# A change to a kernel

A Trainium2 kernel in raw Bass. Each change is traced through the code before it is run; then its result is given, and at the end why.

## The inputs

From the reference program:

~~~python
D_MODEL = 1024
BATCH = 1
SEQ = 256
DEPTH = 2
CTX_LEN = 256
GRID_W = 64
Q_BLOCK = 128
ROPE_THETA = 10000.0
EPS = 1e-6
MLA_HEADS = 6
MLA_Q_RANK = 256
MLA_KV_RANK = 128
MLA_NOPE = 64
MLA_ROPE = 32
MLA_V = 64
MLA_WIDTH = MLA_HEADS * MLA_V
GQA_HEADS = 6
GQA_KV_HEADS = 2
GQA_HEAD_DIM = 64
GQA_WIDTH = GQA_HEADS * GQA_HEAD_DIM
CONV_CH = 256
CONV_K = 31
MIX_WIDTH = MLA_WIDTH + GQA_WIDTH + CONV_CH
L_MLA_KV = 0
L_MLA_KR = L_MLA_KV + MLA_KV_RANK
L_GQA_K = L_MLA_KR + MLA_ROPE
L_GQA_V = L_GQA_K + GQA_KV_HEADS * GQA_HEAD_DIM
KV_COLS = L_GQA_V + GQA_KV_HEADS * GQA_HEAD_DIM
OFF_MLA_Q = 0
OFF_KV = OFF_MLA_Q + MLA_Q_RANK
OFF_GQA_Q = OFF_KV + KV_COLS
OFF_CONV = OFF_GQA_Q + GQA_WIDTH
OFF_GATE = OFF_CONV + 2 * CONV_CH
IN_COLS = OFF_GATE + MIX_WIDTH
N_MIXERS = 3
DA_HEADS = 8
DA_HEAD_DIM = 64
DA_V_DIM = 2 * DA_HEAD_DIM
ROPE_F = DA_HEAD_DIM // 4
FN_GROUPS = 8
FN_GROUP_DIM = D_MODEL // FN_GROUPS
HY_ORDER = 2
HY_EMB = 33
HY_BANDS = (HY_EMB - 1) // 2
def setup_inputs(seed=0):
    out = dict(first_inputs(seed))
    for name, value in second_inputs(seed + 1).items():
        if name != "x":
            out[name + "_2"] = value
    return out
def setup_inputs(seed=0):
    import zlib
    import numpy as np
    out = dict(_drawn_inputs(seed))
    spreads = {}
    factors = {'ctx': 3.001,
     'norm_w': 5.288,
     'b_mod': 4.539,
     'mla_q_norm': 7.526,
     'mla_kv_norm': 8.0,
     'gqa_q_norm': 8.0,
     'gqa_k_norm': 8.0,
     'conv_dw_b': 8.0,
     'conv_ln_w': 8.0,
     'conv_ln_b': 8.0,
     'conv_pw_b': 8.0,
     'norm1_g_2': 8.0,
     'norm2_g_2': 3.69,
     'attn_lq1_2': 5.543,
     'attn_lk1_2': 8.0,
     'attn_subln_g_2': 8.0,
     'fnet_b_o_2': 7.095,
     'final_g_2': 2.839}
    for name, (base, spread) in spreads.items():
        noise = np.random.default_rng([zlib.crc32(name.encode()), seed]).standard_normal(out[name].shape)
        drawn = base * np.exp(spread * noise) if base else spread * noise
        out[name] = __import__('jax').numpy.asarray(drawn.astype(out[name].dtype))
    for name, factor in factors.items():
        out[name] = (out[name] * factor).astype(out[name].dtype)
    return out
~~~

## The kernel

This version passes the check below. Parts that the changes do not touch are left out, as marked.

~~~python
from contextlib import ExitStack
import math
import numpy as np
import concourse.bass as bass
from concourse import mybir
F32 = mybir.dt.float32
F32R = mybir.dt.float32r
I32 = mybir.dt.int32
U32 = mybir.dt.uint32
ALU = mybir.AluOpType
ACT = mybir.ActivationFunctionType
AX_X = mybir.AxisListType.X
P = 128
D = 1024
KT = D // P
LAT = 256
TOK = 512
EPS = 1e-6
GRID_W = 64
THETA = 10000.0
MLA_HEADS, NOPE, ROPE, MLA_V, Q_RANK = 6, 64, 32, 64, 256
QK = NOPE + ROPE
GQA_D = 64
CONV_CH, CONV_K = 256, 31
PAD = CONV_K // 2
ROW = LAT + 2 * PAD
C_Q, C_KV, C_KR, C_GK, C_GV, C_GQ, C_CONV, C_GATE, C_END = 0, 256, 384, 416, 544, 672, 1056, 1568, 2592
UQ_COLS, UKV_COLS = MLA_HEADS * QK, MLA_HEADS * (NOPE + MLA_V)
DA_HEADS = 8
D_FF = 3584
FF_TILES = D_FF // P
EXPERTS = 8
SLOTS = 128
OVER = 3
FAR = 4096.0
LAM_INIT = 0.8 - 0.6 * math.exp(0.0)
SLOT = 4096
RING = 4
MOE_RING = 7
HALF = SLOT // 2
HI_RING = 3
DVE_SHARE = 1664
FF_CHUNKS = D_FF // 512
R_NORM, R_N1, R_N2, R_FB, R_FINAL, R_FINAL2, R_C, R_BMOD, R_ADA, R_ALL = 0, 2, 4, 6, 7, 8, 9, 13, 19, 31
S_MQ, S_MKV, S_GQ, S_GK, S_DWB, S_LNW, S_LNB, S_PWB, S_SUB, S_ALL = 0, 4, 6, 8, 10, 14, 18, 22, 26, 27
T_ID, T_ONES, T_BONES, T_ROT, T_ROT32 = 0, 128, 256, 384, 512
T_COS, T_SIN, T_COS32, T_SIN32 = 544, 800, 1056, 1312
T_DFT, T_DFTC, T_DFTS, T_IOTA, T_UPPER, T_SEL, T_PART, T_RED, T_ALL = 1568, 1824, 2336, 2848, 3104, 3232, 3234, 3235, 3240
# ... lines 49 to 54 left out
    def rotation(n, half):
        r = np.zeros((n, n), np.float32)
        for m in range(n):
            if m % (2 * half) < half:
                r[m + half, m] = -1.0
            else:
                r[m - half, m] = 1.0
        return r
    def angles(n, half):
        tok = np.arange(LAT)
        freqs = (np.float32(THETA) ** (-np.arange(half, dtype=np.float32) / np.float32(half))).astype(np.float32)
        m = np.arange(n)
        pos = np.where((m // (2 * half) % 2 == 0)[:, None], (tok // GRID_W)[None, :], (tok % GRID_W)[None, :])
        ang = pos.astype(np.float32) * freqs[m % half][:, None]
        return np.cos(ang.astype(np.float64)), np.sin(ang.astype(np.float64))
# ... lines 70 to 92 left out
    def __init__(self):
        self.g = 0
    def next(self):
        b, n = self.g % 8, self.g // 8
        self.g += 1
        return b, n
    def skip(self, n):
        self.g += n
def weight_chunks(a):
    def cols(w, c0, c1):
        return [(w[:, c0:c1].rearrange("(k p) n -> p k n", p=P), c1 - c0, 0)]
    def mods(m):
        w = (a["w_mod"][0], a["w_mod"][1], a["ada_w_2"][0], a["ada_w_2"][1])[m]
        return [(f"mod{m}.{c}", cols(w, 512 * c, 512 * c + 512)) for c in range(w.shape[1] // 512)]
    def layer(l):
        w = a["w_in"][l]
        small = [(a["mla_w_uq"][l].rearrange("(k p) n -> p k n", p=P), UQ_COLS, 0),
                 (a["mla_w_ukv"][l].rearrange("(k p) n -> p k n", p=P), UKV_COLS, 2 * UQ_COLS)]
        inner = [("in.q", cols(w, C_Q, C_GK)), ("in.kv", cols(w, C_GK, C_GQ)), ("in.gq", cols(w, C_GQ, C_CONV)),
                 ("in.conv", cols(w, C_CONV, C_GATE)), ("in.g0", cols(w, C_GATE, C_GATE + 512)),
                 ("in.g1", cols(w, C_GATE + 512, C_END)), ("small", small)]
        return inner, [("pw", cols(a["conv_pw_w"][l], 0, CONV_CH))] + [(f"out{c}", cols(a["w_out"][l], 512 * c, 512 * c + 512)) for c in range(2)]
# ... lines 115 to 127 left out
def build(nc, a, table, out, dumps=None):
# ... lines 129 to 137 left out
    with ExitStack() as ctx:
        def sb(name, shape, dt=F32):
            return ctx.enter_context(nc.sbuf_tensor(name, shape, dt))
        def sem(name):
            return ctx.enter_context(nc.semaphore(name))
        S_SCRATCH = 21400
        with ExitStack() as under:
            ring, H, modrow, scratch = [under.enter_context(nc.sbuf_tensor(name, shape, F32)) for name, shape in (
# ... lines 146 to 148 left out
        X = sb("X", [P, KT, TOK])
        tab = sb("tab", [P, T_ALL])
        vec = sb("vec", [P, KT, 32])
        svec = sb("svec", [P, 32])
        taps = sb("taps", [P, 2, 2 * CONV_K])
# ... lines 154 to 167 left out
        def view(off, *shape, memory=scratch):
            n = int(np.prod(shape))
            assert off + n <= S_SCRATCH, (off, shape)
            v = memory[:, off:off + n]
            if len(shape) == 2:
                return v.rearrange("p (a b) -> p a b", a=shape[0])
            if len(shape) == 3:
                return v.rearrange("p (a b c) -> p a b c", a=shape[0], b=shape[1])
            return v
# ... lines 177 to 180 left out
        QM = view(0, MLA_HEADS, TOK)
        KM = view(3072, MLA_HEADS, TOK)
        QG = view(6144, 3, TOK)
        KG = view(7680, 2, TOK)
        VM = view(8704, 4, MLA_HEADS * MLA_V)
        VG = view(10240, 4, P)
        GATE = view(10752, KT, TOK)
        SQ = view(10752, 7, TOK)
        UP = view(14848, 2, 2, ROW)
        UP_FLAT = view(14848, 4 * ROW)
        CONV = view(15992, 2, TOK)
        PR = view(17016, 2, 2, TOK)
        PT = view(19064, 2, 4, LAT)
        CQ = view(17016, 2, TOK)
        CKV = view(18040, TOK)
        KR = view(18552, TOK)
        SIG = view(19064, TOK)
        ROTS = view(19576, TOK)
# ... lines 199 to 205 left out
        HID = view(0, FF_TILES, LAT)
        SI2 = view(FF_TILES * LAT, 2, LAT)
        FG = view(12288, KT, 2, LAT)
        M0 = (MOE_RING - RING) * SLOT
        H2T = view(M0, 2, D)
        HE = view(M0 + 2048, KT, SLOTS, memory=scratch_r)
        HE_LO = modrow_r[:, :, :]
        PICK = view(M0 + 3072, 2, 2, P)
        PGT = view(M0 + 3584, LAT)
        SIL = cond[:, :, :, :].rearrange("p a b c -> p (a b c)")
        HIDDEN = view(M0 + 3840, 512)
        HT = view(M0 + 4352, 2, 4, SLOTS, memory=scratch_r)
        HT_LO = view(M0 + 5376, 2, 4, SLOTS, memory=scratch_r)
        YS = view(M0 + 2048, D)
        HI_PARTS = [H_r[:, 0:HALF], H_r[:, HALF:2 * HALF], view(M0 + 6400, HALF, memory=scratch_r)]
        R0 = M0 + 6400 + HALF
        LG = view(R0, 2, 8)
        MX = view(R0 + 16, 2, 8)
        IXF = view(R0 + 48, 2, 8)
        OH1 = view(R0 + 64, 2, 8)
        OH2 = view(R0 + 80, 2, 8)
        MASK = view(R0 + 96, 2, 8)
        GW = view(R0 + 112, 2, 8)
        DIF = view(R0 + 128, 2)
        EXD = view(R0 + 130, 2)
        G1 = view(R0 + 132, 2)
        G2 = view(R0 + 134, 2)
        POSM = view(R0 + 136, 2, 8)
        NMSK = view(R0 + 152, 2, 8)
        OVR = view(R0 + 168, 1)
        RNK = view(R0 + 169, 1)
        SELR = view(R0 + 170, 3)
        LISTF = view(R0 + 173, 32)
        IXU = sb("IXU", [P, 2, 8], U32)
        LIST = sb("LIST", [1, 32], I32)
        bank = [ctx.enter_context(nc.psum_tensor(f"bank{b}", [P, 512], F32)) for b in range(8)]
# ... lines 242 to 261 left out
        dve_chain = sem("dve_chain")
        pool_chain = sem("pool_chain")
        cond_ready = sem("cond_ready")
        squares_ready = sem("squares_ready")
        seed_ready = sem("seed_ready")
        root_ready = sem("root_ready")
        scaled_ready = sem("scaled_ready")
        h_ready = sem("h_ready")
        rope_ready = sem("rope_ready")
        keys_ready = sem("keys_ready")
        max_ready = sem("max_ready")
        prob_ready = sem("prob_ready")
        conv_ready = sem("conv_ready")
        conv_sq = sem("conv_sq")
        conv_act = sem("conv_act")
        lam_in = sem("lam_in")
        diff_ready = sem("diff_ready")
        expdiff_ready = sem("expdiff_ready")
        mask_ready = sem("mask_ready")
        sel_ready = sem("sel_ready")
        list_ready = sem("list_ready")
        pick_ready = sem("pick_ready")
        hi_ready = sem("hi_ready")
        lo_ready = sem("lo_ready")
        lo_rest_ready = sem("lo_rest_ready")
# ... lines 287 to 292 left out
        block = ctx.enter_context(nc.Block())
        def queries(l):
            return TOK if l == 0 else LAT
        def streams(n):
            return [(s, s * LAT, (s + 1) * LAT) for s in range(n // LAT)]
        FILL = [[(1, c) for c in range(6)] + [(2, c) for c in range(6)], [(2, c) for c in range(6, 12)],
                [(3, c) for c in range(12)]]
        def attention_steps(units, fill):
            gap, sent = units // len(fill), 0
            for u in range(units + 2):
                if u < units:
                    yield "scores", u
                if 1 <= u <= units:
                    yield "scale", u - 1
                if u >= 2:
                    yield "values", u - 2
                if u % gap == 0 and sent < len(fill):
                    if sent:
                        yield "mod second", fill[sent - 1]
                    yield "mod first", fill[sent]
                    sent += 1
            assert sent == len(fill)
            yield "mod second", fill[-1]
        def unit1(l, u):
            per = 4 if l == 0 else 2
            stream = u % per // 2
            return u // per, stream, u % 2, (TOK, LAT)[stream]
        def norm_params(i):
            return [(TOK, 0, 1, 0, R_NORM), (TOK, 1, 1, 0, R_NORM + 1), (LAT, None, None, None, R_FINAL),
                    (TOK, 2, 1, 0, R_N1), (LAT, 2, 4, 3, R_N2), (LAT, 3, 1, 0, R_N1 + 1),
                    (LAT, 3, 4, 3, R_N2 + 1), (LAT, None, None, None, R_FINAL2)][i]
        def squares(i):
            return view(10752 if i < 5 else 12288, KT, TOK)
        def layer_specs(l):
            nq = queries(l)
            return [([SQ[:, 0, 0:nq], SQ[:, 1, 0:nq]], 1, 1, nq), ([SQ[:, 2, :]], 2, 1, TOK),
                    ([SQ[:, 3, :]], 3, 2, TOK)] + [([SQ[:, 4 + j, 0:nq]], 3, 2, nq) for j in range(3)]
        def conv_specs(l):
            return [([PR[:, 0, c, 0:queries(l)] for c in range(2)], 1, 1, queries(l))]
        DA_SPECS = [([Q2[:, h, 0:LAT]], 2, 1, LAT) for h in range(DA_HEADS)]
        def spec_columns(specs):
            at, c = [], 0
            for _, _, nb, n in specs:
                at.append(c)
                c += nb * (n // P)
            return at, c
        def moe_order():
            order = []
            for i in range(FF_CHUNKS):
                order.append(("w1", i))
                order.append(("w3", i))
                if i:
                    order.append(("w2", i - 1))
            return order + [("w2", FF_CHUNKS - 1)]
        def moe_source(kind, e, i):
            w = a[f"moe_{kind}_2"][0]
            if kind == "w2":
                return w[bass.ds(e, 1), 512 * i:512 * i + 512, :].rearrange("e (k p) n -> p (e k) n", p=P)
            return w[bass.ds(e, 1), :, 512 * i:512 * i + 512].rearrange("e (k p) n -> p (e k) n", p=P)
        def moe_slot(s, kind):
            v = ring[:, s * SLOT:(s + 1) * SLOT] if s < RING else scratch[:, (s - RING) * SLOT:(s - RING + 1) * SLOT]
            return v.rearrange("p (k n) -> p k n", k=4 if kind == "w2" else KT)
        def half_chunks():
            return [(2 * c + half, c, kind, i, half) for c, (kind, i) in enumerate(moe_order()) for half in range(2)]
        HALVES = 2 * len(moe_order())
        assert HALVES % HI_RING == 0 and len(moe_order()) % MOE_RING == 0
        def half_slot(h, in_ring, in_scratch):
            s, off = h // 2 % MOE_RING, h % 2 * HALF
            memory, s = (in_ring, s) if s < RING else (in_scratch, s - RING)
            return memory[:, s * SLOT + off:s * SLOT + off + HALF]
        def raw_half(h):
            return half_slot(h, ring, scratch)
        def low_half(h):
            return half_slot(h, ring_r, scratch_r)
# ... lines 367 to 385 left out
        OUT = view(M0, 2, D)
        def row(v):
            return v.rearrange("(a d) -> a d", a=1)
        small_loads = [(rows[r:r + src.shape[0], :], src) for r, src in (
# ... lines 390 to 393 left out
            (R_ADA, a["ada_b_2"].rearrange("l (r d) -> (l r) d", d=D)))]
        small_loads += [(srows[r:r + src.shape[0], :], src) for r, src in (
            (S_MQ, a["mla_q_norm"].rearrange("l (r d) -> (l r) d", d=P)), (S_MKV, a["mla_kv_norm"]),
            (S_DWB, a["conv_dw_b"].rearrange("l (r d) -> (l r) d", d=P)),
            (S_LNW, a["conv_ln_w"].rearrange("l (r d) -> (l r) d", d=P)),
            (S_LNB, a["conv_ln_b"].rearrange("l (r d) -> (l r) d", d=P)),
            (S_PWB, a["conv_pw_b"].rearrange("l (r d) -> (l r) d", d=P)),
            (S_SUB, a["attn_subln_g_2"]))]
        for c in (0, 64):
            small_loads.append((srows[S_GQ:S_GQ + 2, c:c + 64], a["gqa_q_norm"]))
            small_loads.append((srows[S_GK:S_GK + 2, c:c + 64], a["gqa_k_norm"]))
        small_loads.append((dwrows[0:2 * CONV_K, :], a["conv_dw_w"].rearrange("l k c -> (l k) c")))
        small_loads.append((router[:, :, :], a["moe_router_2"][0].rearrange("(k p) e -> p k e", p=P)))
        small_loads += [(lqk[:, i:i + 1], a[name].rearrange("a d -> d a"))
                        for i, name in enumerate(("attn_lq1_2", "attn_lk1_2", "attn_lq2_2", "attn_lk2_2"))]
        VECTORS_IN = 16 * len(small_loads)
        @block.sync
        def _(sp):
            sp.dma_start(xin[:, 0:2, :], a["x"][0].rearrange("(t p) d -> p t d", p=P)).then_inc(x_landed, 16)
            sp.dma_start(xin[:, 2:4, :], a["ctx"][0].rearrange("(t p) d -> p t d", p=P)).then_inc(x_landed, 16)
            for i, (_, parts) in enumerate(chunks):
                s = i % RING
                if i >= RING:
                    sp.wait_ge(weights_used[s], i // RING)
                for src, width, off in parts:
                    k = src.shape[1]
                    dst = ring[:, s * SLOT + off:s * SLOT + off + k * width].rearrange("p (k n) -> p k n", k=k)
                    sp.dma_start(dst, src).then_inc(weights_landed[s], 16)
            def pass_loads(e, it):
                for c, (kind, i) in enumerate(moe_order()):
                    s = c % MOE_RING
                    sp.wait_ge(weights_used[s], it * 3 + (used_base[s] + c // MOE_RING))
                    sp.dma_start(moe_slot(s, kind), moe_source(kind, e, i)).then_inc(weights_landed[s], 16)
            with sp.Fori(0, EXPERTS) as e:
                pass_loads(e, e)
            sp.wait_ge(list_ready, 1)
            extra = sp.value_load(LIST[0:1, 12:13], min_val=0, max_val=OVER)
            with sp.If(extra > 0):
                with sp.Fori(0, extra) as r:
                    expert = sp.value_load(LIST[0:1, bass.ds(r + EXPERTS, 1)], min_val=0, max_val=EXPERTS - 1)
                    pass_loads(expert, r + EXPERTS)
                sp.nop()
        turn_log = {}
        @block.gpsimd
        def _(pool):
            nc.gpsimd.memset(UP_FLAT, 0.0).then_inc(pads_clear, 1)
            for l in range(2):
                pool.wait_ge(rope_ready, 8 * l + 4)
                for h in range(MLA_HEADS):
                    last = nc.gpsimd.tensor_copy(KM[64:96, h, :], KR[64:96, :])
                last.then_inc(keys_ready, 1)
            pool.wait_ge(list_ready, 1)
            passes = pool.value_load(LIST[0:1, 11:12], min_val=EXPERTS, max_val=EXPERTS + OVER)
            with pool.Fori(0, passes) as j:
                for h in range(HALVES):
                    pool.wait_ge(hi_ready, j * HALVES + (h + 1))
                    own = slice(DVE_SHARE, HALF)
                    nc.gpsimd.tensor_tensor(low_half(h)[:, own], raw_half(h)[:, own],
                                            HI_PARTS[h % HI_RING][:, own].bitcast(F32), ALU.subtract).then_inc(lo_rest_ready, 1)
        @block.tensor
        def _(pe):
            t = Turns()
            taken_chunks = [0]
            release = []
            counts = {"h": 0, "squares": 0, "roots": 0}
            def product(out_, w, x_, first, last):
                m = nc.tensor.matmul(out_, w, x_, start=first, stop=last)
                if release and not last:
                    m.then_inc(release.pop(0), 1)
                return m
            def start():
                b, n = t.next()
                if n:
                    pe.wait_ge(bank_taken[b], n)
                return b, n
            def group(parts, out_of):
                b, _ = start()
                for i, (w, x_) in enumerate(parts):
                    m = product(out_of(bank[b]), w, x_, i == 0, i == len(parts) - 1)
                m.then_inc(bank_ready[b], 1)
            def chunk(name, k=KT, width=512, off=0):
                i = taken_chunks[0]
                assert chunks[i][0] == name, (chunks[i][0], name)
                taken_chunks[0] += 1
                pe.wait_ge(weights_landed[i % RING], landed_at[i])
                s0 = (i % RING) * SLOT
                return i % RING, ring[:, s0:s0 + k * width].rearrange("p (k n) -> p k n", k=k)
            def transposes(parts):
                b, _ = start()
                for dst, src, n in parts(bank[b]):
                    m = nc.tensor.transpose(dst, src, ident[0:n, 0:n])
                m.then_inc(bank_ready[b], 1)
            def mod_first(m, c):
                s, w = chunk(f"mod{m}.{c}")
                b, _ = start()
                for r in range(2):
                    for q in range(4):
                        last = product(bank[b][32 * q:32 * q + 32, :], cond[:, m // 2, 2 * q + r, :],
                                       w[:, 2 * q + r, :], r == 0, r == 1)
                last.then_inc(bank_ready[b], 1)
                release.append(weights_used[s])
                return b, t.g // 8 - (1 if t.g % 8 == 0 else 0)
# ... lines 496 to 510 left out
            def norm(i):
                n_tok, m = norm_params(i)[:2]
                banks = [start()[0] for _ in range(n_tok // P)]
                for k in range(KT):
                    counts["squares"] += 1
                    pe.wait_ge(squares_ready, counts["squares"])
                    for tt, b in enumerate(banks):
                        last = product(bank[b][:, 0:1], squares(i)[:, k, P * tt:P * tt + P],
                                       tab[:, T_RED:T_RED + 1], k == 0, k == KT - 1)
                        if k == KT - 1:
                            last.then_inc(bank_ready[b], 1)
                spread_roots([(None, 0, 1, n_tok)])
            def spread_roots(specs):
                counts["roots"] += 1
                pe.wait_ge(root_ready, counts["roots"])
                for c0, (_, _, nb, n) in zip(spec_columns(specs)[0], specs):
                    b, _ = start()
                    for tt in range(n // P):
                        for h in range(nb):
                            c, m = c0 + nb * tt + h, P // nb
                            last = nc.tensor.matmul(bank[b][m * h:m * h + m, P * tt:P * tt + P],
                                                    root[:, 3, c:c + 1].broadcast_to([P, m]), ident,
                                                    start=True, stop=True)
                    last.then_inc(bank_ready[b], 1)
            def sums_of_squares(specs):
                b, _ = start()
                for c0, (tiles, red, nb, n) in zip(spec_columns(specs)[0], specs):
                    for tt in range(n // P):
                        for k, sq in enumerate(tiles):
                            last = product(bank[b][:, c0 + nb * tt:c0 + nb * tt + nb], sq[:, P * tt:P * tt + P],
                                           tab[:, T_RED + red:T_RED + red + nb], k == 0, k == len(tiles) - 1)
                last.then_inc(bank_ready[b], 1)
            def h_tiles():
                counts["h"] += KT
                pe.wait_ge(h_ready, counts["h"])
            def columns(w, c0, width, rhs, out_of=None):
                group([(w[:, k, c0:c0 + width], rhs(k)) for k in range(w.shape[1])],
                      out_of or (lambda bk: bk[0:width, 0:rhs(0).shape[-1]]))
            def layer1(l):
                nq = queries(l)
                def hq(k):
                    return H[:, k, 0:nq]
                def hall(k):
                    return H[:, k, :]
# ... lines 555 to 620 left out
                pe.wait_ge(rope_ready, 8 * (l + 1))
                pe.wait_ge(keys_ready, l + 1)
                g = up_turns[-1] + 1
                pe.wait_ge(bank_taken[g % 8], g // 8 + 1)
                pe.wait_ge(bank_taken[v_turn % 8], v_turn // 8 + 1)
                for what, u in attention_steps((24, 12)[l], FILL[l]):
                    if what.startswith("mod"):
                        mod_pair(what, u)
                        continue
                    if what == "scale":
                        continue
                    pair, stream, qt, keys = unit1(l, u)
                    q0, k0 = LAT * stream + P * qt, TOK - keys
                    if what == "scores":
                        for i in range(2):
                            b, _ = start()
                            h = 2 * pair + i
                            if pair < 3:
                                m = product(bank[b][:, 0:keys], QM[0:QK, h, q0:q0 + P], KM[0:QK, h, k0:TOK], True, True)
                            else:
                                h -= MLA_HEADS
                                r = slice(64 * i, 64 * i + 64)
                                m = product(bank[b][:, 0:keys], QG[r, pair - 3, q0:q0 + P],
                                            KG[r, 0 if h // 3 == i else 1, k0:TOK], True, True)
                            m.then_inc(bank_ready[b], 1)
                    else:
# ... lines 647 to 653 left out
                        if qt == 1:
# ... lines 655 to 657 left out
                            for k in range(nk):
                                kt = k0 // P + k
                                for i in range(2):
                                    h = 2 * pair + i
                                    if pair < 3:
                                        v = VM[:, kt, MLA_V * h:MLA_V * h + MLA_V]
                                    else:
                                        kv = (h - MLA_HEADS) // 3
                                        v = VG[:, kt, GQA_D * kv:GQA_D * kv + GQA_D]
                                    last = product(bank[b][64 * i:64 * i + 64, 0:LAT], v, PT[:, i, k, :],
                                                   k == 0, k == nk - 1)
                            last.then_inc(bank_ready[b], 1)
                pe.wait_ge(conv_ready, l + 1)
                group([(ones, CONV[:, c, 0:nq]) for c in range(2)], lambda bk: bk[:, 0:nq])
                pe.wait_ge(conv_sq, l + 1)
                sums_of_squares(conv_specs(l))
                spread_roots(conv_specs(l))
                pe.wait_ge(conv_act, l + 1)
                s, pw = chunk("pw", k=2, width=CONV_CH)
                for c in range(2):
                    group([(pw[:, j, P * c:P * c + P], CONV[:, j, 0:nq]) for j in range(2)], lambda bk: bk[:, 0:nq])
                g = t.g - 1
                release.append(weights_used[s])
                pe_mix_wait = (g % 8, g // 8 + 1)
                for c in range(2):
# ... lines 683 to 688 left out
            def sq_wait(l, back):
                for g in range(t.g - 4 - 9, t.g - 4):
                    pe.wait_ge(bank_taken[g % 8], g // 8 + 1)
# ... lines 692 to 843 left out
                def split_half(kind_, i_):
                    h, _, kind, i, _ = next(halves)
                    assert (kind, i) == (kind_, i_)
                    pe.wait_ge(lo_ready, j * HALVES + (h + 1))
                    pe.wait_ge(lo_rest_ready, j * HALVES + (h + 1))
                    k = 2 if kind == "w2" else 4
                    return [x_.rearrange("p (k n) -> p k n", k=k) for x_ in (HI_PARTS[h % HI_RING], low_half(h))]
                def split_product(out_, w, x_, first, last):
                    product(out_, w[0], x_[0], first, False)
                    product(out_, w[0], x_[1], False, False)
                    return product(out_, w[1], x_[0], False, last)
                def up(b, kind, i):
                    for half in range(2):
                        w = split_half(kind, i)
                        for k in range(4):
                            kk = 4 * half + k
                            last = split_product(bank[b][:, :], [x_[:, kk, :] for x_ in (HE, HE_LO)],
                                                 [x_[:, k, :] for x_ in w], kk == 0, kk == KT - 1)
                        release.append(hi_used)
                    release.append(weights_used[at[kind, i] % MOE_RING])
                    last.then_inc(pass_ready[b], 1)
# ... lines 865 to 935 left out
        def _(act):
            t = Turns()
            chained = [0]
            counts = {"scaled": 0}
            def link(ins):
                chained[0] += 1
                ins.then_inc(act_chain, 1)
                act.wait_ge(act_chain, chained[0])
            act.dma_start(tab[:, :], table).then_inc(table_landed, 16)
            for dst, src in small_loads:
                act.dma_start(dst, src).then_inc(vectors_landed, 16)
            def take(func, dst, src, b, n, **kw):
                act.wait_ge(bank_ready[b], n + 1)
                nc.scalar.activation(dst, src, func, **kw).then_inc(bank_taken[b], 1)
            def copy_and_square(dst, dsq, src, b, n):
                act.wait_ge(bank_ready[b], n + 1)
                nc.scalar.activation(dst, src, ACT.Copy)
                nc.scalar.activation(dsq, src, ACT.Square).then_inc(bank_taken[b], 1)
            def mod_step(what, mc):
                b, n = t.next()
                if what == "mod first":
                    take(ACT.Copy, modrow[:, mc[1] % 2, :], bank[b][:, :], b, n)
            def seed(columns):
                b, n = (t.g - 1) % 8, (t.g - 1) // 8
                act.wait_ge(bank_taken[b], n + 1)
                link(nc.scalar.activation(root[:, 1, 0:columns], root[:, 0, 0:columns], ACT.Ln))
                nc.scalar.activation(root[:, 1, 0:columns], root[:, 1, 0:columns], ACT.Exp, scale=-0.5)\
                    .then_inc(seed_ready, 1)
            def norm(i, written):
                n_tok, m, _, shift, _ = norm_params(i)
                for k in range(KT):
                    if written:
                        act.wait_ge(bank_taken[written[k][0]], written[k][1] + 1)
                    nc.scalar.activation(squares(i)[:, k, 0:n_tok], X[:, k, 0:n_tok], ACT.Square).then_inc(squares_ready, 1)
                t.skip(n_tok // P)
# ... lines 971 to 984 left out
            def x_tiles():
                return [t.next() for _ in range(KT)]
# ... lines 987 to 1020 left out
                def exps(u, turns):
                    _, _, _, keys = unit1(l, u)
                    act.wait_ge(max_ready, 24 * l + u + 1)
                    for i, (b, n) in enumerate(turns):
                        nc.scalar.activation(PR[:, u % 2, i, 0:keys], bank[b][:, 0:keys], ACT.Exp,
                                             scale=QK ** -0.5 if unit1(l, u)[0] < 3 else GQA_D ** -0.5,
                                             bias=nbias[:, u % 2, i:i + 1], accum_out=rsum[:, u % 2, i:i + 1])\
                            .then_inc(bank_taken[b], 1)
# ... lines 1029 to 1099 left out
            def exps2(u, turns):
                act.wait_ge(max_ready, 36 + u + 1)
                for i, (b, n) in enumerate(turns):
                    nc.scalar.activation(PR2[:, u % 2, i, :], bank[b][:, :], ACT.Exp, scale=GQA_D ** -0.5,
                                         bias=nbias[:, u % 2, i:i + 1], accum_out=rsum[:, u % 2, i:i + 1])\
                        .then_inc(bank_taken[b], 1)
# ... lines 1106 to 1191 left out
        def _(dve):
# ... lines 1193 to 1196 left out
            mod_last = {}
            def link(ins):
                chained[0] += 1
                ins.then_inc(dve_chain, 1)
                dve.wait_ge(dve_chain, chained[0])
            def ready():
                b, n = t.next()
                dve.wait_ge(bank_ready[b], n + 1)
                return b, n
            def written(b, n):
                dve.wait_ge(bank_taken[b], n + 1)
            def bcast(x_, shape, axis):
                return x_.unsqueeze(axis).broadcast_to(shape)
            def mod_step(what, mc):
                if what == "mod first":
                    t.skip(1)
                    return
                m, c = mc
                b, n = ready()
                part, k0 = c // 2, 4 * (c % 2)
                r = R_BMOD + 3 * m + part if m < 2 else R_ADA + 6 * (m - 2) + part
                v.tensor_tensor(mod[m][:, 4 * c:4 * c + 4, :], bank[b][:, 0:8].rearrange("p (k s) -> p k s", k=4),
                                bcast(vec[:, k0:k0 + 4, r], [P, 4, 2], 2), ALU.add).then_inc(bank_taken[b], 1)
                mod_last[m] = (b, n)
            def squares_in(columns, per_bank):
                for c in range(0, columns, per_bank):
                    b, n = ready()
                    v.tensor_scalar(root[:, 0, c:c + per_bank], bank[b][:, 0:per_bank], EPS, None, ALU.add)\
                        .then_inc(bank_taken[b], 1)
                written(b, n)
            def newton(columns):
                m, y, p_, r = (root[:, i, 0:columns] for i in range(4))
                counts["roots"] += 1
                dve.wait_ge(seed_ready, counts["roots"])
                link(v.tensor_tensor(p_, y, y, ALU.mult))
                link(v.tensor_tensor(p_, p_, m, ALU.mult))
                link(v.tensor_scalar(p_, p_, -0.5, 1.5, ALU.mult, ALU.add))
                v.tensor_tensor(r, y, p_, ALU.mult).then_inc(root_ready, 1)
            def norm(i, x_written):
# ... lines 1236 to 1246 left out
                for k in range(KT):
# ... lines 1248 to 1254 left out
                    if k == KT - 1:
                        last.then_inc(bank_taken[rb], 1)
                    elif m is not None:
                        last.then_inc(scaled_ready, 1)
                    elif i == 7:
                        last.then_inc(final_scaled, 1)
            def residual(m, part, n_tok, x_written):
                turns = []
                for k in range(KT):
                    b, n = ready()
                    if x_written:
                        written(*x_written[k])
                    for s, t0, t1 in streams(n_tok):
                        last = v.scalar_tensor_tensor(X[:, k, t0:t1], bank[b][:, t0:t1],
                                                      mod[m][:, KT * part + k, s:s + 1], X[:, k, t0:t1],
                                                      ALU.mult, ALU.add)
                    last.then_inc(bank_taken[b], 1)
                    turns.append((b, n))
                return turns
            def rotate(x_, rotated, c_, s_, tmp_, b):
                if counts["rope"]:
                    dve.wait_ge(rope_ready, counts["rope"])
                counts["rope"] += 1
                v.tensor_tensor(tmp_, rotated, s_, ALU.mult).then_inc(bank_taken[b], 1)
                link(v.tensor_tensor(x_, x_, c_, ALU.mult))
                return v.tensor_tensor(x_, x_, tmp_, ALU.add)
            def row_max(u, turns, keys, scale):
                for i, (b, n) in enumerate(turns):
                    dve.wait_ge(bank_ready[b], n + 1)
                    last = v.tensor_reduce(nmax[:, u % 2, i:i + 1], bank[b][:, 0:keys], AX_X, ALU.max, negate=True)
                link(last)
                v.tensor_scalar(nbias[:, u % 2, :], nmax[:, u % 2, :], scale, None, ALU.mult).then_inc(max_ready, 1)
            def layer1(l, x_written):
                nq = queries(l)
                ns = nq // LAT
                t.skip(9)
                for c in range(2):
                    gb, gn = t.next()
                    b, n = ready()
                    dve.wait_ge(bank_taken[gb], gn + 1)
                    if c == 0:
                        dve.wait_ge(pads_clear, 1)
                    v.tensor_tensor(UP[:, c, 0:ns, PAD:PAD + LAT],
                                    bank[b][:, 0:nq].rearrange("p (s t) -> p s t", s=ns),
                                    SIG[:, 0:nq].rearrange("p (s t) -> p s t", s=ns), ALU.mult)\
                        .then_inc(bank_taken[b], 1)
                glu = (b, n)
                columns = spec_columns(layer_specs(l))[1]
                squares_in(columns, columns)
                newton(columns)
                t.skip(4)
                b, n = ready()
                for j in range(2):
                    last = v.scalar_tensor_tensor(CQ[:, j, 0:nq], CQ[:, j, 0:nq],
                                                  svec[:, S_MQ + 2 * l + j:S_MQ + 2 * l + j + 1], bank[b][:, 0:nq],
                                                  ALU.mult, ALU.mult)
                last.then_inc(bank_taken[b], 1)
                for x_, r, w in [(CKV, S_MKV, TOK), (KG[:, 0, :], S_GK, TOK)] \
                        + [(QG[:, j, 0:nq], S_GQ, nq) for j in range(3)]:
                    b, n = ready()
                    v.scalar_tensor_tensor(x_, x_, svec[:, r + l:r + l + 1], bank[b][:, 0:w],
                                           ALU.mult, ALU.mult).then_inc(bank_taken[b], 1)
                t.skip(4 + 2 * MLA_HEADS)
# ... lines 1318 to 1324 left out
                           bcast(cos32, r32, 1), bcast(sin32, r32, 1),
                           ROTS[64:96, :].rearrange("p (h q) -> p h q", h=2), b).then_inc(rope_ready, 1)
                b, n = ready()
                rotate(KR[64:96, 0:LAT], bank[b][64:96, 0:LAT], cos32, sin32, ROTS[64:96, 0:LAT], b)\
                    .then_inc(rope_ready, 1)
                b, n = ready()
                link(rotate(KG[:, 0, 0:LAT], bank[b][:, 0:LAT], cos, sin, ROTS[:, 0:LAT], b))
                v.tensor_copy(KG[0:64, 1, :], KG[64:128, 0, :])
                v.tensor_copy(KG[64:128, 1, :], KG[0:64, 0, :]).then_inc(rope_ready, 1)
                for j in range(3):
                    b, n = ready()
                    rotate(QG[:, j, 0:LAT], bank[b][:, 0:LAT], cos, sin, ROTS[:, 0:LAT], b).then_inc(rope_ready, 1)
                written(*glu)
                def tap_steps():
                    for i in range(CONV_K):
                        for c in range(2):
                            dst = CONV[:, c, 0:nq].rearrange("p (s t) -> p s t", s=ns)
                            src = UP[:, c, 0:ns, i:i + LAT]
                            wt = taps[:, c, CONV_K * l + i:CONV_K * l + i + 1]
                            if i == 0:
                                last = v.tensor_scalar(dst, src, wt, svec[:, S_DWB + 2 * l + c:S_DWB + 2 * l + c + 1],
                                                       ALU.mult, ALU.add)
                            else:
                                last = v.scalar_tensor_tensor(dst, src, wt, dst, ALU.mult, ALU.add)
                        if i < CONV_K - 1:
                            link(last)
                        yield last
                conv = tap_steps()
                units = (24, 12)[l]
                done = 0
                score_turns = {}
                for what, u in attention_steps(units, FILL[l]):
                    if what.startswith("mod"):
                        mod_step(what, u)
                        continue
                    pair, stream, qt, keys = unit1(l, u)
                    if what == "scores":
                        score_turns[u] = [t.next(), t.next()]
                        row_max(u, score_turns[u], keys, QK ** -0.5 if pair < 3 else GQA_D ** -0.5)
                        while done < CONV_K * (u + 1) // units:
                            last = next(conv)
                            done += 1
                            if done == CONV_K:
                                last.then_inc(conv_ready, 1)
                    elif what == "scale":
                        b, n = score_turns[u][1]
                        dve.wait_ge(bank_taken[b], n + 1)
                        link(v.reciprocal(rinv[:, u % 2, :], rsum[:, u % 2, :]))
                        for i in range(2):
                            last = v.tensor_scalar(PR[:, u % 2, i, 0:keys], PR[:, u % 2, i, 0:keys],
                                                   rinv[:, u % 2, i:i + 1], None, ALU.mult)
                        last.then_inc(prob_ready, 1)
                    else:
                        nk = keys // P
                        b, n = ready()
                        v.tensor_copy(PT[:, 0, 0:nk, P * qt:P * qt + P],
                                      bank[b][:, 0:keys].rearrange("p (k q) -> p k q", k=nk)).then_inc(bank_taken[b], 1)
                        t.skip(1)
                        if qt == 1:
                            b, n = ready()
                            t0 = LAT * stream
                            v.tensor_tensor(H[:, pair, t0:t0 + LAT], bank[b][:, 0:LAT], GATE[:, pair, t0:t0 + LAT],
                                            ALU.mult).then_inc(bank_taken[b], 1)
                b, n = ready()
                dve.wait_ge(conv_ready, l + 1)
                for c in range(2):
                    last = v.scalar_tensor_tensor(CONV[:, c, 0:nq], bank[b][:, 0:nq], -1.0 / CONV_CH, CONV[:, c, 0:nq],
                                                  ALU.mult, ALU.add)
                last.then_inc(bank_taken[b], 1)
                written(b, n)
                columns = spec_columns(conv_specs(l))[1]
                squares_in(columns, columns)
                newton(columns)
                rb, _ = ready()
                for c in range(2):
                    last = v.scalar_tensor_tensor(CONV[:, c, 0:nq], CONV[:, c, 0:nq],
                                                  svec[:, S_LNW + 2 * l + c:S_LNW + 2 * l + c + 1],
                                                  bank[rb][:, 0:nq], ALU.mult, ALU.mult)
                last.then_inc(bank_taken[rb], 1)
                for c in range(2):
                    b, n = ready()
                    v.scalar_tensor_tensor(H[:, 6 + c, 0:nq], bank[b][:, 0:nq],
                                           svec[:, S_PWB + 2 * l + c:S_PWB + 2 * l + c + 1], GATE[:, 6 + c, 0:nq],
                                           ALU.add, ALU.mult).then_inc(bank_taken[b], 1)
                return residual(l, 2, nq, x_written)
            v.memset(cond[:, :, :, :], 0.0).then_inc(cleared, 1)
# ... lines 1411 to 1415 left out
            b, n = ready()
            v.tensor_copy(svec[:, 0:S_ALL], bank[b][:, 0:S_ALL])
            v.tensor_copy(taps[:, :, :], bank[b][:, 32:32 + 124].rearrange("p (c k) -> p c k", c=2))\
                .then_inc(bank_taken[b], 1)
            written(b, n)
            link(v.tensor_scalar(subg[:, :], svec[:, S_SUB:S_SUB + 1], 1.0 - LAM_INIT, None, ALU.mult))
            x = []
            for k in range(KT):
# ... lines 1424 to 1457 left out
            for what, u in attention_steps(2 * DA_HEADS, FILL[2]):
# ... lines 1459 to 1463 left out
                elif what == "scale":
# ... lines 1465 to 1470 left out
                    v.scalar_tensor_tensor(PR2[:, s, 0, :], PR2[:, s, 0, :], rinv[:, s, 0:1], PR2[:, s, 1, :],
                                           ALU.mult, ALU.add).then_inc(prob_ready, 1)
                else:
                    t.skip(1 + u % 2)
# ... lines 1475 to 1525 left out
            link(last)
            v.tensor_tensor(MASK, OH1, OH2, ALU.add).then_inc(mask_ready, 1)
            dve.wait_ge(expdiff_ready, 1)
            link(v.tensor_scalar(G2, EXD, 1.0, None, ALU.add))
# ... lines 1530 to 1618 left out
_INS = ['x', 'c', 'ctx', 'c_ctx', 'norm_w', 'w_mod', 'b_mod', 'w_in', 'mla_q_norm', 'mla_w_uq', 'mla_kv_norm',
# ... lines 1620 to 1624 left out
def kernel(**inputs):
# ... lines 1626 to 1629 left out
    for name in _INS:
        arr = np.ascontiguousarray(inputs[name])
        arrays[f"in_{name}"] = arr
        aps[name] = nc.dram_tensor(f"in_{name}", arr.shape, mybir.dt.from_np(arr.dtype), kind="ExternalInput").ap()
    arrays["in_table"] = constant_table()
    table = nc.dram_tensor("in_table", (P, T_ALL), F32, kind="ExternalInput").ap()
    out = nc.dram_tensor("out_0", (1, LAT, D), F32, kind="ExternalOutput").ap()
# ... lines 1637 to 1640 left out
~~~

## The check

Each version is built for the chip and then run in the instruction-level simulator with its race detector on. The run must end, and the outputs must be finite and agree with the reference within bounds. A version can fail by a data race, a semaphore race, a deadlock, NaN or inf, wrong values, a read of memory that it has not written, or a refusal by the build. The simulator fills memory that was never written with NaN and refuses most reads of bytes that still belong to an earlier tile.

## Change 1, to the kernel above

~~~diff
--- before.py
+++ after.py
@@ -442,6 +442,22 @@
                 for h in range(MLA_HEADS):
                     last = nc.gpsimd.tensor_copy(KM[64:96, h, :], KR[64:96, :])
                 last.then_inc(keys_ready, 1)
+                ns = queries(l) // LAT
+                for i in range(CONV_K):
+                    for c in range(2):
+                        dst = CONV[:, c, 0:queries(l)].rearrange("p (s t) -> p s t", s=ns)
+                        src = UP[:, c, 0:ns, i:i + LAT]
+                        tap = taps[:, c, CONV_K * l + i:CONV_K * l + i + 1]
+                        if i == 0:
+                            last = nc.gpsimd.tensor_scalar(
+                                dst, src, tap, svec[:, S_DWB + 2 * l + c:S_DWB + 2 * l + c + 1], ALU.mult, ALU.add)
+                        else:
+                            last = nc.gpsimd.scalar_tensor_tensor(dst, src, tap, dst, ALU.mult, ALU.add)
+                    if i < CONV_K - 1:
+                        last.then_inc(pool_chain, 1)
+                        pool.wait_ge(pool_chain, (CONV_K - 1) * l + i + 1)
+                    else:
+                        last.then_inc(conv_ready, 1)
             pool.wait_ge(list_ready, 1)
             passes = pool.value_load(LIST[0:1, 11:12], min_val=EXPERTS, max_val=EXPERTS + OVER)
             with pool.Fori(0, passes) as j:
@@ -1298,7 +1314,6 @@
                                     bank[b][:, 0:nq].rearrange("p (s t) -> p s t", s=ns),
                                     SIG[:, 0:nq].rearrange("p (s t) -> p s t", s=ns), ALU.mult)\
                         .then_inc(bank_taken[b], 1)
-                glu = (b, n)
                 columns = spec_columns(layer_specs(l))[1]
                 squares_in(columns, columns)
                 newton(columns)
@@ -1334,24 +1349,7 @@
                 for j in range(3):
                     b, n = ready()
                     rotate(QG[:, j, 0:LAT], bank[b][:, 0:LAT], cos, sin, ROTS[:, 0:LAT], b).then_inc(rope_ready, 1)
-                written(*glu)
-                def tap_steps():
-                    for i in range(CONV_K):
-                        for c in range(2):
-                            dst = CONV[:, c, 0:nq].rearrange("p (s t) -> p s t", s=ns)
-                            src = UP[:, c, 0:ns, i:i + LAT]
-                            wt = taps[:, c, CONV_K * l + i:CONV_K * l + i + 1]
-                            if i == 0:
-                                last = v.tensor_scalar(dst, src, wt, svec[:, S_DWB + 2 * l + c:S_DWB + 2 * l + c + 1],
-                                                       ALU.mult, ALU.add)
-                            else:
-                                last = v.scalar_tensor_tensor(dst, src, wt, dst, ALU.mult, ALU.add)
-                        if i < CONV_K - 1:
-                            link(last)
-                        yield last
-                conv = tap_steps()
                 units = (24, 12)[l]
-                done = 0
                 score_turns = {}
                 for what, u in attention_steps(units, FILL[l]):
                     if what.startswith("mod"):
@@ -1361,11 +1359,6 @@
                     if what == "scores":
                         score_turns[u] = [t.next(), t.next()]
                         row_max(u, score_turns[u], keys, QK ** -0.5 if pair < 3 else GQA_D ** -0.5)
-                        while done < CONV_K * (u + 1) // units:
-                            last = next(conv)
-                            done += 1
-                            if done == CONV_K:
-                                last.then_inc(conv_ready, 1)
                     elif what == "scale":
                         b, n = score_turns[u][1]
                         dve.wait_ge(bank_taken[b], n + 1)
~~~

### Trace

1. The diff, hunk by hunk.
 - Pool block: after the KM copies, each layer gains 31 taps x 2 channel tiles. They read `UP`, `taps` and `svec` and write `CONV`. `pool_chain` chains the taps and `conv_ready` closes the layer.
 - DVE `layer1`: `glu = (b, n)` goes.
 - DVE `layer1`: `written(*glu)`, `tap_steps`, `conv` and `done` go.
 - DVE attention loop: the `while done < ...` loop with its `conv_ready` increment goes.
 - No bank turn, tensor size or allocation changes.

2. Operand legality on Pool. `UP`, `CONV`, `taps` and `svec` are SBUF tensors or views of scratch, and no bank is named, so the rule that GpSimd has no PSUM access is not touched. For l=0, ns=2: `dst` is [128,2,256] and `src` is `UP[:, c, 0:2, i:i+256]` with a row of 286. At i=30 the slice is 30:286, exactly ROW = 256+30. For l=1, ns=1 and both are [128,1,256]. The tap is column 31*l+i of 62, at most 61. The bias column is S_DWB+2*l+c = 10..13, and S_LNW starts at 14. Both pointer scalars are fp32 [P,1]. All operands start at partition 0, so each Q7 core stays in its own 16 partitions. Whether the builder offers `scalar_tensor_tensor` on this engine the Trainium skill does not say. The kernel already runs `tensor_tensor` and `tensor_copy` there, so this remains a residual doubt without a line against it.

3. Who writes `UP` before Pool's first read? The pads come from Pool's own `memset(UP_FLAT)`. The interior comes from DVE: `v.tensor_tensor(UP[:, c, 0:ns, PAD:PAD + LAT] ...)`. The new reader has only `pool.wait_ge(rope_ready, 8 * l + 4)`, and `written(*glu)` is gone. Is the GLU write covered? In DVE order it comes before `squares_in`, `newton`, the norm scalings and all the rotations. Three QG, one KG and the printed KR rotation account for five of the eight increments per layer, so KR is the fourth. The printed KM copy needs exactly that value. `rotate` waits for the previous `rope_ready`, so value 4 is reached only by the fourth DVE instruction. The skill describes VectorE as a strict FIFO. Moreover `newton` holds three `link` waits on DVE completion between the GLU write and the rotations, so the GLU write has finished before the rotations issue. Pool's wait therefore covers `UP`; the old `written(*glu)` served a DVE read that no longer exists.

4. Pads against the interior: DVE waits `pads_clear` at c == 0, in both layers, before writing, and Pool follows DVE through `rope_ready`. The memset is thus also finished before the taps read. `taps` and `svec` are copied by DVE in the prologue with `written(b, n)` behind them, long before layer 0, so they too are covered.

5. Pool tap chain, by hand. l=0, i=0: c=0 writes CONV tile 0, c=1 writes tile 1 and increments `pool_chain` to 1; the wait is 30*0+0+1 = 1. i=1: both read and write `dst`, count 2, wait 2. i=15: count 16, wait 16. i=29: count 30, wait 30. i=30: no chain step, `conv_ready` becomes 1. l=1, i=0: count 31, wait 30+0+1 = 31; i=29: 60, wait 60; i=30: `conv_ready` becomes 2. The whole printed Pool block has no other `pool_chain` use, so the base is zero.
 Is the c=0 instruction covered when only c=1 increments? GpSimd is described as strict FIFO per Q7 core, and an instruction completes only when all eight cores are done. A core finishes its share of c=0 before starting c=1, so completion of c=1 on all cores implies c=0 done. The wait between dependent Pool instructions is present at each tap.

6. Does the earlier start of CONV writing collide with other users of the bytes? CONV occupies words 15992..17016. `UP` ends at 14848+4*286 = 15992; `PR` and `CQ` start at 17016. `SQ` ends at 14336 and GATE and `squares(i)` end at 14848. KR (18552), SIG (19064) and ROTS (19576) lie above. While Pool now overlaps the remaining rotations and the QG work, none of those touch CONV. FG (12288..16384) and the MoE views overlap but belong to later phases. Some views in lines 199 to 205, and the load buffers, are left out; prologue uses end before the banks whose copies precede `rope_ready`.

7. CONV from layer 0 to layer 1. The last readers of layer 0 are the PE `pw` groups; ACT's rewriting of CONV precedes them through `conv_act`. DVE consumes those groups with `ready()`, then runs the residual, the next norm and the layer-1 rotations before `rope_ready` reaches 12. Pool waits for 12 at l=1, so the overwrite is ordered.
 `UP` in the other direction: could DVE's layer-1 GLU overwrite what Pool still reads? DVE still executes `dve.wait_ge(conv_ready, l + 1)` in layer 0 before the mean subtraction; value 1 comes from Pool's final tap. That closes the reuse of `UP` also.

8. Readers of the finished taps. PE: `pe.wait_ge(conv_ready, l + 1)` before the ones product. DVE: the retained wait just quoted, now across engines, before `CONV = bank * -1/256 + CONV`. DVE additionally waits `bank_ready` of the group that read CONV, so it does not overwrite under PE. ACT's square is gated in left-out lines; it must follow DVE's mean subtraction, which itself follows Pool. `conv_ready` now has a single incrementing engine, once per layer, so each value has one source.

9. Waits lost with the removed DVE block: `written(*glu)` and 30 `link` waits per layer. Did any other DVE read lean on them? In the attention loop `row_max` links `nmax` before `nbias`; `reciprocal` has its own link and follows the `bank_taken` wait for ACT's `rsum` and PR. The PT copies and H products follow `ready()`. `nbias[u%2]` is rewritten at u after the scale step of u-2 waited on ACT. `mod_step` results: in layer 0 the residual uses tiles computed earlier; in layer 1 it uses mod[1], filled during layer 0. Between them stand the later `row_max` and `newton` links. No dependent pair loses its wait. `conv`, `done` and `glu` have no remaining printed use.

10. Progress. Pool increments `keys_ready` before the taps, so PE's attention is not held by them. The taps wait only on Pool itself; PE and DVE wait for `conv_ready` after attention. Pool reaches `list_ready` after both layers, as the MoE part needs. In layer 1, `rope_ready` 12 needs DVE past `conv_ready` 1, which Pool has already issued. No cycle appears. Bank turns are untouched because the taps took none.

11. Values: the same taps, order, bias and multiply-add in fp32, with layer slices using `queries(l)` as before. Only the engine differs.

12. Weighing: no fault found. The riskiest new access is Pool's read of `UP` in layer 0, closed by `pool.wait_ge(rope_ready, 8 * l + 4)` behind DVE's GLU write; the reuse is closed by DVE's `conv_ready` wait. What remains is the doubt whether the build accepts `scalar_tensor_tensor` on Pool. The forecast is a pass.

Verdict before the run: it passes the check (chance of passing: 85 in 100).

### Result

The version was refused by the build.

~~~text
ValueError: I-500: Engine Pool is invalid for TensorScalarPtr instruction. Must be DVE. A scalar_tensor_tensor runs only on the Vector engine (DVE), and the compiler refuses the program. Use nc.vector.scalar_tensor_tensor
  line 1630, in kernel: build(nc, aps, table, out)
  line 437, in build: @block.gpsimd
  line 455, in _: last = nc.gpsimd.scalar_tensor_tensor(dst, src, tap, dst, ALU.mult, ALU.add)
~~~

## Trying a fix

The build refuses `nc.gpsimd.scalar_tensor_tensor` at line 455: Pool cannot run that form. Steps 2 and 12 left this as a doubt and forecast a pass. At tap 0 only `tensor_scalar` is issued, and it got past the builder; tap 1 issues the refused call. The diff's `else` branch set it off; no other printed Pool line has this form. The convolution must stay on Pool, so the repair splits the step into a multiply and a `tensor_tensor` add. The product needs 2 x 512 words. `H[:, 6 + c, 0:queries(l)]` supplies them: the projections have likely read `H` before the KR rotation, and DVE next writes those tiles after `conv_ready`. The add must wait for the multiply, and the next multiply for the add, giving 1 + 2 x 29 + 1 = 60 chain steps per layer.

~~~diff
--- before.py
+++ after.py
@@ -453,8 +453,15 @@
                                 dst, src, tap, svec[:, S_DWB + 2 * l + c:S_DWB + 2 * l + c + 1], ALU.mult, ALU.add)
                         else:
-                            last = nc.gpsimd.scalar_tensor_tensor(dst, src, tap, dst, ALU.mult, ALU.add)
+                            scaled = H[:, 6 + c, 0:queries(l)].rearrange("p (s t) -> p s t", s=ns)
+                            last = nc.gpsimd.tensor_scalar(scaled, src, tap, None, ALU.mult)
+                    if i:
+                        last.then_inc(pool_chain, 1)
+                        pool.wait_ge(pool_chain, 2 * (CONV_K - 1) * l + 2 * i)
+                        for c in range(2):
+                            last = nc.gpsimd.tensor_tensor(CONV[:, c, 0:queries(l)], CONV[:, c, 0:queries(l)],
+                                                           H[:, 6 + c, 0:queries(l)], ALU.add)
                     if i < CONV_K - 1:
                         last.then_inc(pool_chain, 1)
-                        pool.wait_ge(pool_chain, (CONV_K - 1) * l + i + 1)
+                        pool.wait_ge(pool_chain, 2 * (CONV_K - 1) * l + 2 * i + 1)
                     else:
                         last.then_inc(conv_ready, 1)
~~~

Pool now issues only `tensor_scalar`, which got past the builder at tap 0, and `tensor_tensor`, which it already runs. The waits are 60l + 1, then 60l + 2i and 60l + 2i + 1; layer 0 ends at 60 and layer 1 at 120. The new risk is `H`: a left-out reader of tiles 6 and 7 after the fourth rotation would race. DVE's turn order speaks against one, so a pass is likely. Chance of passing: 80 in 100.

The patched version failed with a data race.

~~~text
RaceCondition: Serialization hazard (Pool instruction with Q7 core 0 reading SBUF partitions 64-79 then Pool instruction with Q7 core 4 reading SBUF partitions 64-79): the earlier instruction is Pool instruction #11 and engine Pool is only synchronized with Pool instructions through #5 when the current instruction issues; two Q7 cores both reading, or both writing, the same 16 SBUF partitions at the same time can corrupt data and hang the Pool engine (seen on trn2 hardware). Make the Pool engine wait for the earlier instruction's completion before it issues the current one.
Earlier instruction:
I-496 :  PL TensorCopy out=[dt.float32@scratch_set+1375232:[[21400, 32], [1, 512]]] in=[dt.float32@scratch_set+1388152:[[21400, 32], [1, 512]]]  update:S[keys_ready]++1
Current instruction:
[cut]
~~~

### A second try, on top of the first

The first fault is gone: the build accepts the split tap, and a hazard shows that the refusal hid. The earlier instruction, Pool #11, is the layer's last KM copy: it carries `keys_ready`. Its operand `KR[64:96, :]` starts at partition 64, so Q7 core 0 serves partitions 64-79. The current instruction is cut; it is likely tap 0's `tensor_scalar`, whose operands start at partition 0, so core 4 serves 64-79. Nothing after the copies makes Pool wait: it is synchronised only through #5. The diff set the taps there, and step 2 looked only at the taps. A Pool wait on `keys_ready` for `l + 1` closes both layers. In the other direction, layer 1's copies follow layer 0's taps through DVE's `conv_ready` wait and `rope_ready` 12.

~~~diff
--- before.py
+++ after.py
@@ -443,4 +443,5 @@
                     last = nc.gpsimd.tensor_copy(KM[64:96, h, :], KR[64:96, :])
                 last.then_inc(keys_ready, 1)
+                pool.wait_ge(keys_ready, l + 1)
                 ns = queries(l) // LAT
                 for i in range(CONV_K):
~~~

Pool issues the first tap only after the last KM copy has completed, and with it the five before it on the same cores. The count is one per layer, made by Pool itself before the wait, so no deadlock arises. All taps and the later subtractions start at partition 0. What remains is the risk of a left-out user of `H` tiles 6 and 7 or of `CONV`; a pass is likely. Chance of passing: 82 in 100.

The patched version passed the check.

The run confirms both repairs together on the check; the patched version was not run on a chip. The patch cures the fault and keeps the taps on Pool, giving up the fused step and any overlap of the last copies with tap 0. That `H` tiles 6 and 7 are free rests on left-out lines. "Nothing after the copies makes Pool wait" holds only as far as tap 0: `pool.wait_ge(pool_chain, ...)` follows it. The first try's "Pool now issues only" holds for the taps alone; Pool still issues `memset` and `tensor_copy`.

## Why change 1 failed

The deciding rule comes from the message: "A scalar_tensor_tensor runs only on the Vector engine (DVE)". Before the change the multiply-add stood in `tap_steps`, in the DVE block, as `v.scalar_tensor_tensor(dst, src, wt, dst, ...)`. Being on DVE is what made it legal.

The second rule concerns Pool alone. In a compute instruction the Q7 cores are counted from the operand's start partition, so two start partitions can put two cores on one group of 16 partitions. Where both would read that group, or both would write it, Pool must wait for the earlier instruction's completion before it issues the later one. Before the change, `pool.wait_ge(list_ready, 1)` stood between the last copies and the next full-height Pool work.

On a chip. The build refuses this version, so no program exists and nothing reaches a chip.

The trace in hindsight. Step 2 fell short twice. It met the right question, "Whether the builder offers `scalar_tensor_tensor` on this engine", and left it as "a residual doubt without a line against it". Step 12 then forecast a pass over that open point. The support offered was that Pool already runs `tensor_tensor` and `tensor_copy`, which are other instructions.

For compute, the printed Pool block before the change uses only `memset`, `tensor_copy` and `tensor_tensor`. Every printed `scalar_tensor_tensor` is issued through `v` in the DVE code. That left the new pairing of instruction and engine without a precedent; the rule itself had to be known.

Step 2 also wrote "each Q7 core stays in its own 16 partitions". That holds among the taps, but not against the copies into `KM[64:96, h, :]` just before them. Step 5 checked the chain from tap to tap and not the passage from the copies to the first tap. The patched version waits on `keys_ready` there.

Step 6 has a false bound. `squares(i)` ends at 14848 only for `i < 5`; for later norms `view(12288, KT, TOK)` runs to 12288 + 4096 = 16384 and overlaps `CONV`, which starts at 15992. That overlap did not cause either failure.

To carry over. When a change moves work to another engine, check each instruction kind against that engine separately. An accepted `tensor_scalar` or `tensor_tensor` on Pool does not show that `scalar_tensor_tensor` is accepted there. Where the new engine is Pool, compare the start partition of each moved operand with those of the Pool compute work before and after it. Where different Q7 cores would both read, or both write, the same 16 partitions, see that Pool waits for the earlier instruction's completion, and add a wait if nothing yet gives that order.
